# Moving the sliding-window and cross-attention transpose copies from VectorE to ScalarE, and re-spacing the filler work inside the attention loops

A Trainium2 kernel in raw Bass, reviewed for correctness before it was run.

## The reference

~~~python
import math
import jax, jax.numpy as jnp
from jax import lax
import numpy as np
D_MODEL = 1024
BATCH = 1
SEQ = 512
DEPTH = 1
MEM_LEN = 256
ROPE_THETA = 10000.0
RMS_EPS = 1e-6
Q_BLOCK = 128
MLA_HEADS = 8
MLA_NOPE = 64
MLA_ROPE = 32
MLA_V = 64
MLA_Q_RANK = 256
MLA_KV_RANK = 128
SWA_HEADS = 8
SWA_KV_HEADS = 2
SWA_HEAD_DIM = 64
SWA_WINDOW = 128
XA_HEADS = 4
XA_HEAD_DIM = 128
N_EXPERTS = 32
TOP_K = 4
D_EXPERT = 1024
SWIGLU_ALPHA = 1.702
SWIGLU_LIMIT = 7.0
MOE_BLOCK = 128
N_BRANCHES = 3
COL_MLA_Q = MLA_Q_RANK
COL_MLA_KV = MLA_KV_RANK
COL_MLA_KR = MLA_ROPE
COL_SWA_Q = SWA_HEADS * SWA_HEAD_DIM
COL_SWA_K = SWA_KV_HEADS * SWA_HEAD_DIM
COL_SWA_V = SWA_KV_HEADS * SWA_HEAD_DIM
COL_XA_Q = XA_HEADS * XA_HEAD_DIM
COL_GATES = N_BRANCHES * D_MODEL
IN_SPLITS = (
    COL_MLA_Q,
    COL_MLA_Q + COL_MLA_KV,
    COL_MLA_Q + COL_MLA_KV + COL_MLA_KR,
    COL_MLA_Q + COL_MLA_KV + COL_MLA_KR + COL_SWA_Q,
    COL_MLA_Q + COL_MLA_KV + COL_MLA_KR + COL_SWA_Q + COL_SWA_K,
    COL_MLA_Q + COL_MLA_KV + COL_MLA_KR + COL_SWA_Q + COL_SWA_K + COL_SWA_V,
    COL_MLA_Q + COL_MLA_KV + COL_MLA_KR + COL_SWA_Q + COL_SWA_K + COL_SWA_V + COL_XA_Q,
)
D_IN_PROJ = COL_MLA_Q + COL_MLA_KV + COL_MLA_KR + COL_SWA_Q + COL_SWA_K + COL_SWA_V + COL_XA_Q + COL_GATES
kernel_name = "hybrid_mla_swa_xattn_moe_layer"
def rms_norm(x, g):
    xf = x.astype(jnp.float32)
    y = xf * lax.rsqrt(jnp.mean(xf * xf, axis=-1, keepdims=True) + RMS_EPS)
    return (y * g.astype(jnp.float32)).astype(x.dtype)
def rope(x, positions):
    d = x.shape[-1]
    inv_freq = ROPE_THETA ** (-jnp.arange(0, d, 2, dtype=jnp.float32) / d)
    ang = positions.astype(jnp.float32)[..., None] * inv_freq
    cos = jnp.cos(ang)[:, :, None, :]
    sin = jnp.sin(ang)[:, :, None, :]
    xf = x.astype(jnp.float32)
    x1, x2 = xf[..., : d // 2], xf[..., d // 2:]
    out = jnp.concatenate([x1 * cos - x2 * sin, x2 * cos + x1 * sin], axis=-1)
    return out.astype(x.dtype)
def mla_attention(q, k, v):
    b, s, h, dq = q.shape
    dv = v.shape[-1]
    nb = s // Q_BLOCK
    scale = 1.0 / math.sqrt(dq)
    qb = q.reshape(b, nb, Q_BLOCK, h, dq).transpose(1, 0, 2, 3, 4)
    kpos = jnp.arange(s)
    def block(args):
        q_blk, start = args
        sc = jnp.einsum('bqhd,bkhd->bhqk', q_blk, k).astype(jnp.float32) * scale
        qpos = start + jnp.arange(Q_BLOCK)
        sc = jnp.where(kpos[None, :] <= qpos[:, None], sc, -jnp.inf)
        p = jax.nn.softmax(sc, axis=-1).astype(v.dtype)
        return jnp.einsum('bhqk,bkhd->bqhd', p, v)
    o = lax.map(block, (qb, jnp.arange(nb) * Q_BLOCK))
    return o.transpose(1, 0, 2, 3, 4).reshape(b, s, h * dv)
def swa_attention(q, k, v, sinks):
    b, s, hq, dh = q.shape
    hkv = k.shape[2]
    grp = hq // hkv
    w = SWA_WINDOW
    nb = s // w
    scale = 1.0 / math.sqrt(dh)
    qb = q.reshape(b, nb, w, hkv, grp, dh)
    kb = k.reshape(b, nb, w, hkv, dh)
    vb = v.reshape(b, nb, w, hkv, dh)
    zpad = jnp.zeros_like(kb[:, :1])
    kk = jnp.concatenate([jnp.concatenate([zpad, kb[:, :-1]], axis=1), kb], axis=2)
    vv = jnp.concatenate([jnp.concatenate([zpad, vb[:, :-1]], axis=1), vb], axis=2)
    sc = jnp.einsum('bnqhgd,bnkhd->bnhgqk', qb, kk).astype(jnp.float32) * scale
    qi = jnp.arange(w)[:, None]
    kj = jnp.arange(2 * w)[None, :]
    diff = qi + w - kj
    band = (diff >= 0) & (diff < w)
    blk_ok = (jnp.arange(nb)[:, None, None] > 0) | (kj >= w)[None]
    mask = band[None] & blk_ok
    sc = jnp.where(mask[None, :, None, None], sc, -jnp.inf)
    sink = jnp.broadcast_to(sinks.astype(jnp.float32).reshape(1, 1, hkv, grp, 1, 1),
                            sc.shape[:-1] + (1,))
    p = jax.nn.softmax(jnp.concatenate([sc, sink], axis=-1), axis=-1)[..., :-1]
    o = jnp.einsum('bnhgqk,bnkhd->bnqhgd', p.astype(v.dtype), vv)
    return o.reshape(b, s, hq * dh)
def cross_attention(q, km, vm):
    scale = 1.0 / math.sqrt(q.shape[-1])
    sc = jnp.einsum('bshd,bmhd->bhsm', q, km).astype(jnp.float32) * scale
    p = jax.nn.softmax(sc, axis=-1).astype(vm.dtype)
    o = jnp.einsum('bhsm,bmhd->bshd', p, vm)
    return o.reshape(q.shape[0], q.shape[1], -1)
def moe_ffn(xt, w_router, b_router, w_gate_up, b_gate_up, w_down, b_down):
    t, d = xt.shape
    tk = t * TOP_K
    logits = (xt @ w_router + b_router).astype(jnp.float32)
    top_vals, top_idx = lax.top_k(logits, TOP_K)
    gates = jax.nn.softmax(top_vals, axis=-1).astype(xt.dtype)
    flat_e = top_idx.reshape(-1)
    order = jnp.argsort(flat_e)
    sorted_e = flat_e[order]
    counts = jax.ops.segment_sum(jnp.ones((tk,), jnp.int32), flat_e, num_segments=N_EXPERTS)
    padded = ((counts + MOE_BLOCK - 1) // MOE_BLOCK) * MOE_BLOCK
    padded_end = jnp.cumsum(padded)
    padded_start = padded_end - padded
    group_start = jnp.cumsum(counts) - counts
    rank = jnp.arange(tk) - group_start[sorted_e]
    dest = padded_start[sorted_e] + rank
    n_blocks = -(-tk // MOE_BLOCK) + N_EXPERTS
    n_rows = n_blocks * MOE_BLOCK
    token_of_row = jnp.full((n_rows,), t, jnp.int32).at[dest].set((order // TOP_K).astype(jnp.int32))
    weight_of_row = jnp.zeros((n_rows,), xt.dtype).at[dest].set(gates.reshape(-1)[order])
    block_expert = jnp.clip(jnp.searchsorted(padded_end, jnp.arange(n_blocks) * MOE_BLOCK, side='right'),
                            0, N_EXPERTS - 1)
    xpad = jnp.concatenate([xt, jnp.zeros((1, d), xt.dtype)], axis=0)
    def expert_block(args):
        rows, e = args
        xb = xpad[rows]
        gu = xb @ w_gate_up[e] + b_gate_up[e]
        x_glu = jnp.minimum(gu[:, :D_EXPERT], SWIGLU_LIMIT)
        x_lin = jnp.clip(gu[:, D_EXPERT:], -SWIGLU_LIMIT, SWIGLU_LIMIT)
        hdn = x_glu * jax.nn.sigmoid(SWIGLU_ALPHA * x_glu) * (x_lin + 1.0)
        return hdn @ w_down[e] + b_down[e]
    y = lax.map(expert_block, (token_of_row.reshape(n_blocks, MOE_BLOCK), block_expert))
    y = y.reshape(n_rows, d) * weight_of_row[:, None]
    out = jnp.zeros((t + 1, d), xt.dtype).at[token_of_row].add(y)
    return out[:t]
def setup_inputs(seed: int = 0) -> dict:
    key = jax.random.key(seed)
    ks = jax.random.split(key, 32)
    f32 = jnp.float32
    def w(k, shape, fan_in):
        return jax.random.normal(k, shape, f32) * (fan_in ** -0.5)
    def gain(k, shape):
        return 1.0 + 0.05 * jax.random.normal(k, shape, f32)
    def bias(k, shape):
        return 0.01 * jax.random.normal(k, shape, f32)
    L = DEPTH
    return {
        "x": jax.random.normal(ks[0], (BATCH, SEQ, D_MODEL), f32),
        "mem": jax.random.normal(ks[1], (BATCH, MEM_LEN, D_MODEL), f32),
        "positions": jnp.broadcast_to(jnp.arange(SEQ, dtype=jnp.int32), (BATCH, SEQ)),
        "g_mix": gain(ks[2], (L, D_MODEL)),
        "w_in": w(ks[3], (L, D_MODEL, D_IN_PROJ), D_MODEL),
        "g_mla_q": gain(ks[4], (L, MLA_Q_RANK)),
        "w_mla_uq": w(ks[5], (L, MLA_Q_RANK, MLA_HEADS * (MLA_NOPE + MLA_ROPE)), MLA_Q_RANK),
        "g_mla_kv": gain(ks[6], (L, MLA_KV_RANK)),
        "w_mla_ukv": w(ks[7], (L, MLA_KV_RANK, MLA_HEADS * (MLA_NOPE + MLA_V)), MLA_KV_RANK),
        "w_mla_o": w(ks[8], (L, MLA_HEADS * MLA_V, D_MODEL), MLA_HEADS * MLA_V),
        "swa_sinks": 0.5 * jax.random.normal(ks[9], (L, SWA_HEADS), f32),
        "w_swa_o": w(ks[10], (L, SWA_HEADS * SWA_HEAD_DIM, D_MODEL), SWA_HEADS * SWA_HEAD_DIM),
        "g_mem": gain(ks[11], (L, D_MODEL)),
        "w_mem_kv": w(ks[12], (L, D_MODEL, 2 * XA_HEADS * XA_HEAD_DIM), D_MODEL),
        "w_xa_o": w(ks[13], (L, XA_HEADS * XA_HEAD_DIM, D_MODEL), XA_HEADS * XA_HEAD_DIM),
        "b_gate": bias(ks[14], (L, COL_GATES)),
        "w_out": w(ks[15], (L, D_MODEL, D_MODEL), D_MODEL),
        "g_ffn": gain(ks[16], (L, D_MODEL)),
        "w_router": w(ks[17], (L, D_MODEL, N_EXPERTS), D_MODEL),
        "b_router": bias(ks[18], (L, N_EXPERTS)),
        "w_gate_up": w(ks[19], (L, N_EXPERTS, D_MODEL, 2 * D_EXPERT), D_MODEL),
        "b_gate_up": bias(ks[20], (L, N_EXPERTS, 2 * D_EXPERT)),
        "w_down": w(ks[21], (L, N_EXPERTS, D_EXPERT, D_MODEL), D_EXPERT),
        "b_down": bias(ks[22], (L, N_EXPERTS, D_MODEL)),
        "g_final": gain(ks[23], (D_MODEL,)),
    }
def reference(x, mem, positions, g_mix, w_in, g_mla_q, w_mla_uq, g_mla_kv, w_mla_ukv, w_mla_o,
              swa_sinks, w_swa_o, g_mem, w_mem_kv, w_xa_o, b_gate, w_out, g_ffn,
              w_router, b_router, w_gate_up, b_gate_up, w_down, b_down, g_final):
    b, s, d = x.shape
    h = x
    for l in range(DEPTH):
        xn = rms_norm(h, g_mix[l])
        proj = xn @ w_in[l]
        cq, ckv, kr, qs, kswa, vswa, qx, gate_logits = jnp.split(proj, IN_SPLITS, axis=-1)
        q_mla = (rms_norm(cq, g_mla_q[l]) @ w_mla_uq[l]).reshape(b, s, MLA_HEADS, MLA_NOPE + MLA_ROPE)
        q_mla = jnp.concatenate([q_mla[..., :MLA_NOPE], rope(q_mla[..., MLA_NOPE:], positions)], axis=-1)
        kv_mla = (rms_norm(ckv, g_mla_kv[l]) @ w_mla_ukv[l]).reshape(b, s, MLA_HEADS, MLA_NOPE + MLA_V)
        k_rope = jnp.broadcast_to(rope(kr[:, :, None, :], positions), (b, s, MLA_HEADS, MLA_ROPE))
        k_mla = jnp.concatenate([kv_mla[..., :MLA_NOPE], k_rope], axis=-1)
        v_mla = kv_mla[..., MLA_NOPE:]
        out_mla = mla_attention(q_mla, k_mla, v_mla) @ w_mla_o[l]
        q_swa = rope(qs.reshape(b, s, SWA_HEADS, SWA_HEAD_DIM), positions)
        k_swa = rope(kswa.reshape(b, s, SWA_KV_HEADS, SWA_HEAD_DIM), positions)
        v_swa = vswa.reshape(b, s, SWA_KV_HEADS, SWA_HEAD_DIM)
        out_swa = swa_attention(q_swa, k_swa, v_swa, swa_sinks[l]) @ w_swa_o[l]
        kv_mem = rms_norm(mem, g_mem[l]) @ w_mem_kv[l]
        m = mem.shape[1]
        k_mem = kv_mem[..., : XA_HEADS * XA_HEAD_DIM].reshape(b, m, XA_HEADS, XA_HEAD_DIM)
        v_mem = kv_mem[..., XA_HEADS * XA_HEAD_DIM:].reshape(b, m, XA_HEADS, XA_HEAD_DIM)
        out_xa = cross_attention(qx.reshape(b, s, XA_HEADS, XA_HEAD_DIM), k_mem, v_mem) @ w_xa_o[l]
        gates = jax.nn.sigmoid((gate_logits + b_gate[l]).astype(jnp.float32)).astype(x.dtype)
        gates = gates.reshape(b, s, N_BRANCHES, d)
        merged = gates[:, :, 0] * out_mla + gates[:, :, 1] * out_swa + gates[:, :, 2] * out_xa
        h = h + merged @ w_out[l]
        hn = rms_norm(h, g_ffn[l]).reshape(b * s, d)
        h = h + moe_ffn(hn, w_router[l], b_router[l], w_gate_up[l], b_gate_up[l],
                        w_down[l], b_down[l]).reshape(b, s, d)
    return rms_norm(h, g_final)
_drawn_inputs = setup_inputs
def setup_inputs(seed=0):
    import zlib
    import numpy as np
    out = dict(_drawn_inputs(seed))
    spreads = {}
    factors = {'swa_sinks': 6.118, 'b_gate': 18.985, 'b_gate_up': 8.0, 'b_down': 8.0, 'g_mla_q': 3.635}
    for name, (base, spread) in spreads.items():
        noise = np.random.default_rng([zlib.crc32(name.encode()), seed]).standard_normal(out[name].shape)
        drawn = base * np.exp(spread * noise) if base else spread * noise
        out[name] = __import__('jax').numpy.asarray(drawn.astype(out[name].dtype))
    for name, factor in factors.items():
        out[name] = (out[name] * factor).astype(out[name].dtype)
    return out
~~~

## The kernel before

This version passed the check below.

Parts that the change does not touch are left out, as marked.

~~~python
from contextlib import ExitStack
import numpy as np
import concourse.bass as bass
from concourse import mybir
P = 128
ALU = mybir.AluOpType
ACT = mybir.ActivationFunctionType
AX = mybir.AxisListType
F32 = mybir.dt.float32
F32R = mybir.dt.float32r
BF16 = mybir.dt.bfloat16
I32 = mybir.dt.int32
U32 = mybir.dt.uint32
D = 1024
SEQ = 512
MEM = 256
T = SEQ // P
M = MEM // P
KT = D // P
EPS = 1e-6
THETA = 10000.0
MLA_H, NOPE, ROPE, VD = 8, 64, 32, 64
QK = NOPE + ROPE
QR, KVR = 256, 128
SWA_H, SWA_KV, SD = 8, 2, 64
GRP = SWA_H // SWA_KV
XA_H, XD = 4, 128
NE, TOPK, DE = 32, 4, 1024
ALPHA, LIMIT = 1.702, 7.0
HALF = DE // 2
CQ, CKV, CKR = 0, QR, QR + KVR
CQS = CKR + ROPE
CKS = CQS + SWA_H * SD
CVS = CKS + SWA_KV * SD
CQX = CVS + SWA_KV * SD
CG = CQX + XA_H * XD
NEG = -1e30
ROUND = 1.5 * 2.0 ** 23
TWO_PI = 2.0 * float(np.pi)
PI_A = 6.28125
PI_B = float(np.float32(TWO_PI - PI_A))
PI_C = float(TWO_PI - PI_A - PI_B)
PI_SAFE = 3.1415925
NOWHERE = float(2 ** 22)
MAX_OVER = 16
CH = 12
RING = 3
ERING = 4
RAW = 8
def make_plan():
    panels, chunks, steps = {}, [], []
    def panel(name, weight, col, n, kt, per, outs):
        ids = []
        for k0 in range(0, kt, per):
            ids.append(len(chunks))
            chunks.append((name, weight, col, n, k0, per))
        panels[name] = dict(ids=ids, per=per, n=n, outs=outs)
    def mm(name):
        p = panels[name]
        return [("mm", name, ci, oi) for ci in range(len(p["ids"])) for oi in range(len(p["outs"]))]
    HALVED = ["P1", "P2", "P3"] + [f"{g}{b}{hf}" for g in "GO" for b in range(2) for hf in range(2)]
    panel("MK", "w_mem_kv", 0, 512, KT, 4, [(m, 0, 512) for m in range(M)])
    panel("P0", "w_in", 0, CQS, KT, 4, [(t, 0, CQS) for t in range(T)])
    panel("MV", "w_mem_kv", 512, 512, KT, 4, [(m, 0, 512) for m in range(M)])
    panel("UQ", "w_mla_uq", 0, MLA_H * QK, QR // P, 2, [(t, h * 384, 384) for t in range(T) for h in range(2)])
    panel("UKV", "w_mla_ukv", 0, 1024, 1, 1, [(t, h * 512, 512) for t in range(T) for h in range(2)])
    panel("P1", "w_in", CQS, 512, KT, 4, [(t, 0, 512) for t in range(T)])
    panel("P2", "w_in", CKS, 256, KT, 8, [(t, 0, 256) for t in range(T)])
    panel("P3", "w_in", CQX, 512, KT, 4, [(t, 0, 512) for t in range(T)])
    outw = ["w_mla_o", "w_swa_o", "w_xa_o"]
    for b in range(3):
        for hf in range(2):
            panel(f"G{b}{hf}", "w_in", CG + b * D + hf * 512, 512, KT, 4, [(t, 0, 512) for t in range(T)])
            panel(f"O{b}{hf}", outw[b], hf * 512, 512, 4, 4, [(t, 0, 512) for t in range(T)])
    for hf in range(2):
        panel(f"W{hf}", "w_out", hf * 512, 512, KT, 4, [(t, 0, 512) for t in range(T)])
    units = [("mla", h, qt) for h in range(MLA_H) for qt in range(T)]
    units += [("swa", h, n) for h in range(SWA_H) for n in range(T)]
    units += [("xa", h, qt) for h in range(XA_H) for qt in range(T)]
    def attend(first, last, filler):
        filler = [x for s in filler for x in ([("begin", *s[1:]), s] if s[0] == "mm" and s[1] in HALVED else [s])]
        n = last - first + 2
        done = 0
        for i in range(n):
            if first + i < last:
                steps.append(("S", first + i))
            if i >= 1 and first + i - 1 < last:
                steps.append(("T", first + i - 1))
            if i >= 2:
                steps.append(("AV", first + i - 2))
            upto = len(filler) * (i + 1) // n
            steps.extend(filler[done:upto])
            done = upto
    steps += [("square", i) for i in range(M)] + [("norm", 0), ("split", 0)]
    steps += [("turn", "mem", m, r) for m in range(M) for r in range(2)]
    steps += [("square", M), ("square", M + 1), ("split", 1), ("square", M + 2), ("square", M + 3)]
    steps += [("norm", 1), ("split", 2)]
    steps += mm("MK")
    steps += [("turn", "x", t, r) for t in range(T) for r in range(2)]
    steps.append(("angles",))
    steps += mm("P0")
    steps.append(("norm", 2))
    steps += mm("MV")
    steps += [("turn", "kx", j) for j in range(2)]
    steps.append(("keys",))
    steps += [("turn", "c", t) for t in range(T)]
    steps += mm("UQ") + mm("UKV")
    steps += [("turn", "qm", h) for h in range(MLA_H)] + [("turn", "km", h) for h in range(MLA_H)]
    fill = mm("P1") + mm("P2") + [("turn", "qs", j) for j in range(GRP)] + mm("P3")
    fill += [("turn", "ks", 0)] + [("turn", "qx", h) for h in range(XA_H)]
    attend(0, 32, fill)
    steps += [("turn", "att", 0, t) for t in range(T)]
    attend(32, 64, mm("G00") + mm("O00") + mm("G01") + mm("O01"))
    steps += [("turn", "att", 1, t) for t in range(T)]
    attend(64, 80, mm("G10") + mm("O10") + mm("G11") + mm("O11"))
    steps += [("turn", "att", 2, t) for t in range(T)]
    steps += mm("G20") + mm("O20") + mm("G21") + mm("O21")
    steps += [("turn", "m", t, r) for t in range(T) for r in range(2)]
    w1 = mm("W1")
    steps += mm("W0")[:T] + [("late",)] + mm("W0")[T:] + w1[:T]
    for t in range(T):
        steps += [w1[T + t], ("gain", t)]
        if t >= 1:
            steps.append(("turn_h", t - 1))
        if t >= 2:
            steps.append(("logits", t - 2))
    steps += [("turn_h", T - 1), ("logits", T - 2), ("logits", T - 1)]
    plan, waiting_hi, waiting_lo = [], [], []
    for s in steps:
        plan.append(s)
        if s[0] in ("mm", "turn", "begin"):
            if waiting_hi:
                plan.append(("hi", *waiting_hi.pop(0)))
            if waiting_lo:
                lo = waiting_lo.pop(0)
                if lo:
                    plan.append(("lo", *lo))
        if s[0] == "mm":
            p = panels[s[1]]
            c = p["ids"][s[2]] + RING
            if s[3] == len(p["outs"]) - 1 and c < len(chunks):
                waiting_hi += [(c, 0), (c, 1)]
                waiting_lo += [None] * (1 + len(waiting_hi) - 2 - len(waiting_lo)) + [(c, 0), (c, 1)]
    assert not waiting_hi and not waiting_lo
    return panels, chunks, units, plan
def build_layer(nc, x, mem, positions, g_mix, w_in, g_mla_q, w_mla_uq, g_mla_kv, w_mla_ukv, w_mla_o,
                swa_sinks, w_swa_o, g_mem, w_mem_kv, w_xa_o, b_gate, w_out, g_ffn, w_router, b_router,
                w_gate_up, b_gate_up, w_down, b_down, g_final, out):
    panels, chunks, units, steps = make_plan()
    weights = dict(w_in=w_in, w_mem_kv=w_mem_kv, w_mla_uq=w_mla_uq, w_mla_ukv=w_mla_ukv,
                   w_mla_o=w_mla_o, w_swa_o=w_swa_o, w_xa_o=w_xa_o, w_out=w_out)
    NF = len(chunks)
    U = len(units)
    owner = []
    ticket_of = {}
    def ticket(key, who):
        ticket_of[key] = len(owner)
        owner.append(who)
    for s in steps:
        if s[0] == "turn":
            ticket(s, "v")
        if s[0] == "mm" and s[2] == 0:
            ticket(("out", s[1], s[3]), "a" if s[1][0] == "G" or s[1] in ("UKV",) else "v")
    for name in ("rank", "count", "GT", "ends"):
        ticket(name, "v")
    for t in range(T):
        for hf in range(2):
            ticket(("bias", t, hf), "v")
    xn_rows = nc.dram_tensor("xn_rows", [SEQ, D], F32, kind="Internal").ap()
    y_rows = nc.dram_tensor("y_rows", [SEQ * TOPK, D], F32, kind="Internal").ap()
    with ExitStack() as ctx:
        base = nc.sbuf_base
        base += (-base) % 64
        K = 1024
        def at(name, shape, dt, kb, extra=0):
            size = int(np.prod(shape[1:])) * (2 if dt == BF16 else 4)
            off = int(kb * K) + extra
            assert base + off + size <= nc.sbuf_top, (name, off, size)
            return nc.alloc_sbuf_tensor_at(name, shape, dt, offset=base + off)
        hi = [at(f"w_hi{i}", [P, 2048], F32R, kb) for i, kb in enumerate((0, 8, 16, 152))]
        lo = [at(f"w_lo{i}", [P, 2048], F32R, kb) for i, kb in enumerate((24, 32, 40, 120))]
        raw = at("w_raw", [P, RING, 2048], F32, 48)
# ... lines 183 to 191 left out
        ang_k = at("ang_k", [P, T, 48], F32, 133)
        qT = at("qT", [P, MLA_H, SEQ], F32, 104)
        kT = at("kT", [P, MLA_H, SEQ], F32, 120)
        attT_hi = at("attT_hi", [P, 4, SEQ], F32R, 104)
        attT_lo = at("attT_lo", [P, 4, SEQ], F32R, 112)
# ... lines 197 to 200 left out
        memT_lo = at("memT_lo", [P, KT, MEM], F32R, 144)
        qm = at("qm", [P, T, MLA_H, QK], F32, 136)
        km = at("km", [P, T, MLA_H, QK], F32, 148)
        att_mla = at("att_mla", [P, T, 512], F32, 136)
        gate = at("gate", [P, T, 512], F32, 136)
# ... lines 206 to 212 left out
        cT_lo = at("cT_lo", [P, 3, SEQ], F32R, 166)
        qsT = at("qsT", [P, GRP, SEQ], F32, 160)
        ksT = at("ksT", [P, SEQ], F32, 168)
        vs = at("vs", [P, T, SWA_KV * SD], F32, 170)
        kmr = at("kmr", [P, M, 512], F32, 172)
# ... lines 218 to 309 left out
        GT = at("GT", [3 * NE, SEQ], F32R, 132)
# ... lines 311 to 314 left out
        PA = [ctx.enter_context(nc.psum_tensor(f"PA{i}", [P, 512], F32)) for i in range(4)]
        SC = [ctx.enter_context(nc.psum_tensor(f"SC{i}", [P, 512], F32)) for i in range(2)]
        PTb = ctx.enter_context(nc.psum_tensor("PTb", [P, 512], F32))
        OB = ctx.enter_context(nc.psum_tensor("OB", [P, 512], F32))
        def sem(name):
            return ctx.enter_context(nc.semaphore(name))
# ... lines 321 to 358 left out
        NCONST = 12
        LATE = 8
        def unit_size(unit):
            kind, _, qt = unit
            if kind == "mla":
                return (qt + 1) * P, QK ** -0.5
            if kind == "swa":
                return (P if qt == 0 else 2 * P), SD ** -0.5
            return MEM, XD ** -0.5
        def freed(n):
            who = owner[n]
            return (free_v if who == "v" else free_a), sum(1 for w in owner[:n + 1] if w == who)
        def final_chunk(c):
            return c == panels[chunks[c][0]]["ids"][-1]
        def used_up(c):
            if final_chunk(c):
                name = chunks[c][0]
                return ticket_done, ticket_of[("out", name, len(panels[name]["outs"]) - 1)] + 1
            return used, sum(1 for d in range(c + 1) if not final_chunk(d))
        def turn_of(cc, after_another, before_another):
            if cc == 0 and after_another:
                return -2
            return cc + 1 if cc >= CH - 2 and before_another else cc
        def expert_slot(i, par):
            def slot(w):
                c = par * CH + w
                return c % RAW, i * (2 * CH // RAW) + (c // RAW + 1)
            return slot
        def further_slot(j):
            def slot(w):
                per_block = 2 if w % RAW < CH - RAW else 1
                return w % RAW, j * per_block + (NE * CH // RAW + w // RAW + 1)
            return slot
        NU = sum(1 for c in range(NF) if not final_chunk(c))
        def take(eng, key):
            n = ticket_of[key]
            if n >= 4:
                eng.wait_ge(*freed(n - 4))
            return PA[n % 4]
        def bank(key):
            return PA[ticket_of[key] % 4]
        def yk(t, k):
            m = k * T + t
            return yk_early[m // 2][:, m % 2, :] if k < TOPK - 1 else yk_last[:, t, :]
        block = ctx.enter_context(nc.Block())
        @block.sync
        def _(sp):
            def rows_load(i):
                src = mem[0, i * P:(i + 1) * P, :] if i < M else x[0, (i - M) * P:(i - M + 1) * P, :]
                sp.dma_start(rows[:, i, :], src).then_inc(rows_in[i], 16)
            def chunk_load(c):
                name, w, col, n, k0, per = chunks[c]
                src = weights[w][0, k0 * P:(k0 + per) * P, col:col + n].rearrange("(k p) n -> p k n", p=P)
                dst = raw[:, c % RING, 0:per * n].rearrange("p (k n) -> p k n", k=per)
                if c >= RING:
                    sp.wait_ge(lo_ready, c - RING + 1)
                sp.dma_start(dst, src).then_inc(raw_in[c % RING], 16)
            rows_load(0)
            rows_load(1)
            sp.dma_start(gmem_b[:, :], g_mem[0:1, :].to_broadcast([P, D])).then_inc(gmem_in, 16)
            chunk_load(0)
            rows_load(M)
            rows_load(M + 1)
# ... lines 422 to 448 left out
            def expert_load(e, cc, slot):
                dst = raw_moe[slot][:, :]
                if cc < 8:
                    hf, k0 = cc // 4, (cc % 4) * 2
                    for k in range(2):
                        src = w_gate_up[0, bass.ds(e, 1), (k0 + k) * P:(k0 + k + 1) * P, :] \
                            .rearrange("o p (s f n) -> (o p) s f n", s=2, f=2)[:, :, hf, :]
                        sp.dma_start(dst[:, k * 1024:(k + 1) * 1024].rearrange("p (s n) -> p s n", s=2),
                                     src).then_inc(moe_in[slot], 16)
                else:
                    k0 = (cc - 8) * 2
                    src = w_down[0, bass.ds(e, 1), k0 * P:(k0 + 2) * P, :].rearrange("o (k p) n -> (o p) k n", p=P)
                    sp.dma_start(dst.rearrange("p (k n) -> p k n", k=2), src).then_inc(moe_in[slot], 32)
            def pair_order(first, last):
                order = [(0, 0)] if first else []
# ... lines 464 to 610 left out
        def _(act):
            def split(c, part=None):
                size = chunks[c][5] * chunks[c][3]
                a, b = {None: (0, size), 0: (0, size // 2), 1: (size // 2, size)}[part]
                if part != 1:
                    act.wait_ge(raw_in[c % RING], 16 * (c // RING + 1))
                    if c >= RING:
                        act.wait_ge(*used_up(c - RING))
                ins = act.activation(hi[c % RING][:, a:b], raw[:, c % RING, a:b], ACT.Copy)
                if part != 0:
                    ins.then_inc(hi_ready, 1)
# ... lines 622 to 628 left out
            def angles():
# ... lines 630 to 633 left out
                act.wait_ge(bg_in, 32)
                act.activation(bg[:, :], bg_raw[:, :], ACT.Copy).then_inc(bg_hi, 1)
            roots = 0
            for s in steps:
# ... lines 638 to 646 left out
                elif s[0] == "norm":
                    roots += 1
                    act.wait_ge(var_done, roots)
                    a, b = ((0, M), (M, M + T), (8, 16))[s[1]]
                    act.activation(stat[:, a:b], stat[:, a:b], ACT.Sqrt).then_inc(root_done, 1)
                elif s[0] == "turn":
                    kind, n = s[1], ticket_of[s]
                    pb = bank(s)
                    if kind in ("mem", "x", "c", "att", "m"):
                        act.wait_ge(ticket_done, n + 1)
                        v = pb[:, :].rearrange("p (k n) -> p k n", n=P)
                        sc = 1.0
                        if kind == "mem":
                            dst = memT_hi[:, 4 * s[3]:4 * s[3] + 4, s[2] * P:(s[2] + 1) * P]
                        elif kind == "x":
                            dst = xT_hi[:, 4 * s[3]:4 * s[3] + 4, s[2] * P:(s[2] + 1) * P]
                        elif kind == "c":
                            dst, v = cT_hi[:, :, s[2] * P:(s[2] + 1) * P], v[:, 0:3, :]
                        elif kind == "att":
                            dst = attT_hi[:, :, s[3] * P:(s[3] + 1) * P]
                        else:
                            dst, sc = mT_hi[:, 4 * s[3]:4 * s[3] + 4, s[2] * P:(s[2] + 1) * P], 0.5
                        act.activation(dst, v, ACT.Copy, scale=sc).then_inc(part_hi, 1)
                elif s[0] == "mm":
                    _, name, ci, oi = s
                    p = panels[name]
                    last = ci == len(p["ids"]) - 1
                    key = ("out", name, oi)
                    if last and name == "P0":
                        act.wait_ge(ticket_done, ticket_of[key] + 1)
                        square(bank(key)[:, CQ:CQ + QR], 8 + oi)
                        square(bank(key)[:, CKV:CKV + KVR], 12 + oi)
                    elif last and name == "UKV":
                        t, half = oi // 2, oi % 2
                        act.wait_ge(ticket_done, ticket_of[key] + 1)
                        v = bank(key)[:, :].rearrange("p (h d) -> p h d", h=4)
                        act.activation(km[:, t, 4 * half:4 * half + 4, 0:NOPE], v[:, :, 0:NOPE], ACT.Copy).then_inc(row_k, 1)
                        act.activation(vm[:, t, 256 * half:256 * half + 256].rearrange("p (h d) -> p h d", h=4),
                                       v[:, :, NOPE:NOPE + VD], ACT.Copy).then_inc(free_a, 1)
                    elif last and name[0] == "G":
                        act.wait_ge(ticket_done, ticket_of[key] + 1)
                        b, hf = int(name[1]), int(name[2])
                        if (b, hf) != (0, 0):
                            prev = f"O{b}{hf - 1}" if hf else f"O{b - 1}1"
                            act.wait_ge(*freed(ticket_of[("out", prev, oi)]))
                        act.activation(gate[:, oi, :], bank(key)[:, :], ACT.Tanh, scale=0.5).then_inc(free_a, 1)
                elif s[0] == "S":
                    u = s[1]
# ... lines 695 to 706 left out
                elif s[0] == "late":
                    act.wait_ge(late_in, 16 * LATE)
                    act.activation(bb[:, :], bb_raw[:, :], ACT.Copy)
                    act.activation(bdn[:, :], bdn_raw[:, :], ACT.Copy).then_inc(biases_hi, 1)
                elif s[0] == "gain":
                    t = s[1]
# ... lines 713 to 716 left out
                elif s[0] == "turn_h":
                    t = s[1]
                    act.wait_ge(h_turned, 2 * t + 1)
                    act.activation(hgT[:, 0:4, t * P:(t + 1) * P],
                                   PTb[:, :].rearrange("p (k n) -> p k n", n=P), ACT.Copy).then_inc(hT_copied_a, 1)
                elif s[0] == "T":
                    u = s[1]
                    n, _ = unit_size(units[u])
                    act.wait_ge(t_done, u + 1)
                    if u >= 2:
                        act.wait_ge(av_done, u - 1)
                    act.activation(probsT[:, u % 2, 0:n], PTb[:, 0:n], ACT.Copy).then_inc(pt_done, 1)
            roots += 1
            act.wait_ge(var_done, roots)
# ... lines 731 to 733 left out
            for t in range(T):
                act.activation(hs[:, t, :], hs[:, t, :], ACT.Copy, scale=stat[:, 16 + t:17 + t]).then_inc(hs_ready, 1)
            for t in range(T):
                act.wait_ge(hs_ready, t + 1)
                act.dma_start(xn_rows[t * P:(t + 1) * P, :], hs[:, t, :]).then_inc(hs_stored, 16)
            def esplit(w, n, place):
                slot, (rs, loads) = w % ERING, place(w)
                act.wait_ge(moe_in[rs], loads * 32)
                act.wait_ge(used, n * CH + (NU + w - ERING + 1))
                act.activation(hi[slot][:, :], raw_moe[rs][:, :], ACT.Copy).then_inc(hi_ready, 1)
            act.wait_ge(sub_done, 1)
            act.activation(gk[:, :, :], gk[:, :, :], ACT.Exp).then_inc(gexp_done, 1)
# ... lines 746 to 752 left out
            def hidden_hi(half, n):
                act.wait_ge(ht_turned, n * 2 + half + 1)
                act.activation(hT_hi[:, 4 * half:4 * half + 4, :],
                               OB[:, :].rearrange("p (k n) -> p k n", n=P), ACT.Copy).then_inc(ht_hi, 1)
            def x_hi(par, r, n):
                act.wait_ge(xt_turned, n * 2 + r + 1)
                act.activation(exT_hi[:, par, 4 * r:4 * r + 4, :],
                               PTb[:, :].rearrange("p (k n) -> p k n", n=P), ACT.Copy).then_inc(xt_hi, 1)
            def y_copy(n, before_another):
                act.wait_ge(used, n * CH + (NU + turn_of(CH - 1, True, before_another) + 1))
                act.wait_ge(y_stored, n * 16 + 16)
                act.activation(y_sb[:, 0:512], SC[0][:, :], ACT.Copy).then_inc(y_ready, 1)
                act.activation(y_sb[:, 512:1024], SC[1][:, :], ACT.Copy).then_inc(y_ready, 1)
            def body(n, par, ahead, place, place_next=None):
                esplit(5, n, place)
# ... lines 768 to 790 left out
            x_hi(0, 1, 0)
            act.wait_ge(ticket_done, len(owner))
            esplit(3, 0, expert_slot(0, 0))
            esplit(4, 0, expert_slot(0, 0))
# ... lines 795 to 817 left out
        def _(pe):
# ... lines 819 to 836 left out
            def lhs_ready(name, oi):
# ... lines 838 to 848 left out
                pe.wait_ge(*freed(ticket_of[key]))
            def turn(s):
                kind = s[1]
                ps = take(pe, s)
# ... lines 853 to 893 left out
                elif kind == "m":
                    pe.wait_ge(*freed(ticket_of[("out", "O21", T - 1)]))
                    for j in range(4):
                        k = 4 * s[3] + j
                        last = pe.transpose(ps[:, j * P:(j + 1) * P], merged[:, s[2], k * P:(k + 1) * P], ident[:, :])
                last.then_inc(ticket_done, 1)
            def multiply(s):
                kind, name, ci, oi = s
# ... lines 902 to 924 left out
                if final:
                    last.then_inc(ticket_done, 1)
            def scores(u):
                kind, hh, qt = units[u]
# ... lines 929 to 933 left out
                if kind == "mla":
                    pe.wait_ge(*freed(ticket_of[("turn", "km", hh)]))
                    pe.matmul(ps[:, 0:n], qT[0:QK, hh, q], kT[0:QK, hh, 0:n], start=True, stop=True)
                    last = pe.matmul(ps[:, n - P:n], ident_h[:, :], mask_cur[:, :], start=False, stop=True,
                                     skip_group_check=True)
                elif kind == "swa":
                    g, j = hh // GRP, hh % GRP
                    r = slice(SD * g, SD * (g + 1))
                    pe.wait_ge(*freed(ticket_of[("turn", "ks", 0)]))
                    pe.matmul(ps[:, 0:n], qsT[r, j, q], ksT[r, (qt + 1) * P - n:(qt + 1) * P], start=True, stop=True)
                    if qt:
# ... lines 945 to 948 left out
                else:
                    pe.wait_ge(*freed(ticket_of[("turn", "qx", hh)]))
                    last = pe.matmul(ps[:, 0:n], qxT[:, hh, q], kxT[:, hh, :], start=True, stop=True)
                last.then_inc(s_done, 1)
# ... lines 953 to 1012 left out
            for t in range(T):
                for tb in range(t + 1):
                    last = pe.matmul(ps[:, t * NE:(t + 1) * NE], (below if tb == t else ones)[:, :], msk[:, tb, :],
                                     start=(tb == 0), stop=(tb == t))
            last.then_inc(ticket_done, 1)
            ps = take(pe, "count")
            for t in range(T):
                last = pe.matmul(ps[0:NE, 0:P], msk[:, t, :], ones[:, :], start=(t == 0), stop=(t == T - 1))
            last.then_inc(ticket_done, 1)
            def pick_sum(e, n):
                pe.wait_ge(pick_ready, n + 1)
# ... lines 1024 to 1106 left out
            for t in range(T):
                last = pe.transpose(ps[0:3 * NE, t * P:(t + 1) * P], gdense[:, t, :, :].rearrange("p a e -> p (a e)"),
                                    ident[:, :])
            last.then_inc(ticket_done, 1)
            pe.wait_ge(over_ready, 1)
            ps = take(pe, "ends")
            pe.matmul(ps[:, 0:NE], over[:, :], upto32[:, :], start=True, stop=True).then_inc(ticket_done, 1)
            pe.wait_ge(gt_ready, 1)
            pe.wait_ge(biases_ready, 1)
            for t in range(T):
                for hf in range(2):
                    ps = take(pe, ("bias", t, hf))
                    pe.matmul(ps[:, :], GT[:, t * P:(t + 1) * P], bdn[:, hf * 512:(hf + 1) * 512],
                              start=True, stop=True).then_inc(ticket_done, 1)
                if t % 2:
                    turn_x(t // 2, 0)
            pe.wait_ge(*freed(len(owner) - 1))
            pe.wait_ge(xt_ready, 2)
            gate_up(0, 0, 0, False)
# ... lines 1126 to 1143 left out
        def _(dve):
# ... lines 1145 to 1157 left out
            def rope(src, heads, half, freq, t, dst1, dst2, free, ready):
                s4 = src.rearrange("p h (a d) -> p h a d", a=2)
                n = heads * 2 * half
                A = ropeA[:, 0:n].rearrange("p (h a d) -> p h a d", h=heads, a=2)
                B = ropeB[:, 0:n].rearrange("p (h a d) -> p h a d", h=heads, a=2)
# ... lines 1163 to 1201 left out
            for s in steps:
# ... lines 1203 to 1241 left out
                elif s[0] == "turn":
                    kind, n = s[1], ticket_of[s]
                    pb = bank(s)
                    if kind in ("mem", "x", "c", "att", "m"):
                        n_part += 1
                        dve.wait_ge(part_hi, n_part)
                        v = pb[:, :].rearrange("p (k n) -> p k n", n=P)
                        if kind == "mem":
                            a, b = slice(4 * s[3], 4 * s[3] + 4), slice(s[2] * P, (s[2] + 1) * P)
                            dst, hp = memT_lo[:, a, b], memT_hi[:, a, b]
                        elif kind == "x":
                            a, b = slice(4 * s[3], 4 * s[3] + 4), slice(s[2] * P, (s[2] + 1) * P)
                            dst, hp = xT_lo[:, a, b], xT_hi[:, a, b]
                        elif kind == "c":
                            b = slice(s[2] * P, (s[2] + 1) * P)
                            dst, hp, v = cT_lo[:, :, b], cT_hi[:, :, b], v[:, 0:3, :]
                        elif kind == "att":
                            b = slice(s[3] * P, (s[3] + 1) * P)
                            dst, hp = attT_lo[:, :, b], attT_hi[:, :, b]
                        else:
                            a, b = slice(4 * s[3], 4 * s[3] + 4), slice(s[2] * P, (s[2] + 1) * P)
                            dst, hp = mT_lo[:, a, b], mT_hi[:, a, b]
                        if kind == "m":
                            dve.scalar_tensor_tensor(dst, v, 0.5, hp.bitcast(F32), ALU.mult, ALU.subtract).then_inc(free_v, 1)
                        else:
                            dve.tensor_tensor(dst, v, hp.bitcast(F32), ALU.subtract).then_inc(free_v, 1)
                    else:
                        dve.wait_ge(ticket_done, n + 1)
                        if kind == "kx":
                            dst, v = kxT[:, 2 * s[2]:2 * s[2] + 2, :], pb[:, :].rearrange("p (h n) -> p h n", h=2)
                        elif kind in ("qm", "km"):
                            dst, v = (qT if kind == "qm" else kT)[0:QK, s[2], :], pb[0:QK, :]
                        elif kind == "qs":
                            dst, v = qsT[:, s[2], :], pb[:, :]
                        elif kind == "ks":
                            dst, v = ksT[:, :], pb[:, :]
                        else:
                            dst, v = qxT[:, s[2], :], pb[:, :]
                        dve.tensor_copy(dst, v).then_inc(free_v, 1)
                elif s[0] == "mm":
                    _, name, ci, oi = s
                    p = panels[name]
                    final = ci == len(p["ids"]) - 1
                    key = ("out", name, oi)
                    ps = bank(key)
                    t = p["outs"][oi][0]
                    if name[0] == "G" and ci == 0 and oi == 0:
                        if gates_before is not None:
                            dve.wait_ge(*freed(ticket_of[("out", gates_before, T - 1)]))
                        gates_before = name
                        dve.tensor_scalar(sel[:, :], rowid[:, 0:1].to_broadcast([64, P]),
                                          float(int(name[1]) * 2 + int(name[2])), None, ALU.is_equal).then_inc(sel_ready, 1)
                    if final and name[0] != "G" and name != "UKV":
                        dve.wait_ge(ticket_done, ticket_of[key] + 1)
                        if name == "MK":
                            dve.tensor_copy(kmr[:, oi, :], ps[:, :]).then_inc(free_v, 1)
                        elif name == "MV":
                            dve.tensor_copy(vx[:, oi, :], ps[:, :]).then_inc(free_v, 1)
                        elif name == "P0":
                            n_sq += 2
# ... lines 1302 to 1307 left out
                        elif name == "UQ":
                            half = oi % 2
                            v = ps[:, 0:384].rearrange("p (h d) -> p h d", h=4)
                            q = qm[:, t, 4 * half:4 * half + 4, :]
                            link(dve.tensor_copy(q[:, :, 0:NOPE], v[:, :, 0:NOPE]))
                            rope(v[:, :, NOPE:QK], 4, ROPE // 2, 32, t, q[:, :, NOPE:NOPE + ROPE // 2],
                                 q[:, :, NOPE + ROPE // 2:QK], True, True)
                        elif name == "P1":
                            q = rowsB[:, t, :].rearrange("p (j g a d) -> p g j a d", j=GRP, g=SWA_KV, a=2)
# ... lines 1317 to 1325 left out
                        elif name == "P3":
                            dve.tensor_copy(rowsB[:, t, :], ps[:, :]).then_inc(free_v, 1)
                        elif name[0] == "O":
                            b, hf = int(name[1]), int(name[2])
                            dve.wait_ge(*freed(ticket_of[("out", f"G{b}{hf}", t)]))
                            m = merged[:, t, hf * 512:(hf + 1) * 512]
                            if b == 0:
                                dve.scalar_tensor_tensor(m, gate[:, t, :], 1.0, ps[:, :], ALU.add, ALU.mult).then_inc(free_v, 1)
                            else:
                                gated = (ropeA, ropeB)[t % 2]
                                link(dve.scalar_tensor_tensor(gated[:, :], gate[:, t, :], 1.0, ps[:, :], ALU.add, ALU.mult))
                                dve.tensor_tensor(m, m, gated[:, :], ALU.add).then_inc(free_v, 1)
                        elif name[0] == "W":
                            hf = int(name[1])
                            dve.wait_ge(h_in, 16)
                            m = h[:, t, hf * 512:(hf + 1) * 512]
                            dve.tensor_tensor(m, m, ps[:, :], ALU.add).then_inc(free_v, 1)
                elif s[0] == "S":
                    u = s[1]
# ... lines 1345 to 1369 left out
                elif s[0] == "AV":
# ... lines 1371 to 1380 left out
                    dve.wait_ge(av_done, u + 1)
                    dve.tensor_scalar(dst, OB[:, 0:width], r, None, ALU.mult).then_inc(o_done, 1)
            dve.wait_ge(sq_done, n_sq + T)
            roots += 1
# ... lines 1385 to 1412 left out
            link(dve.tensor_reduce(val_e[:, :, :], by_expert(tmp512), AX.X, ALU.add))
            dve.wait_ge(ticket_done, ticket_of["rank"] + 1)
            dve.wait_ge(mask_ready, 1)
            ins = dve.scalar_tensor_tensor(rank_e[:, :, :], bank("rank")[:, 0:T * NE].rearrange("p (t e) -> p t e", t=T),
                                           1.0, msk[:, :, :], ALU.add, ALU.mult)
            ins.then_inc(free_v, 1)
            dve.wait_ge(*freed(ticket_of["rank"]))
            dve.tensor_scalar(rank_e[:, :, :], rank_e[:, :, :], -1.0, None, ALU.add).then_inc(mask_ready, 1)
# ... lines 1421 to 1460 left out
            dve.tensor_copy(gdense[:, :, 1:3, :], gdense[:, :, 0:1, :].to_broadcast([P, T, 2, NE])).then_inc(gd_ready, 1)
            dve.wait_ge(ticket_done, ticket_of["count"] + 1)
            cnt = bank("count")[0:NE, 0:P]
            link(dve.tensor_scalar(over[:, :], cnt, float(P), None, ALU.is_gt))
# ... lines 1465 to 1468 left out
            dve.sem_inc(over_ready, 1)
            dve.wait_ge(ticket_done, ticket_of["GT"] + 1)
            link(dve.tensor_copy(GT[:, :], bank("GT")[0:3 * NE, :]))
            link(dve.tensor_tensor(GT[NE:2 * NE, :], bank("GT")[NE:2 * NE, :], GT[NE:2 * NE, :].bitcast(F32), ALU.subtract))
            dve.sem_inc(free_v, 1)
            dve.sem_inc(gt_ready, 1)
            dve.wait_ge(ticket_done, ticket_of["ends"] + 1)
            link(dve.tensor_copy(ends[:, :], bank("ends")[:, 0:NE]))
            dve.sem_inc(free_v, 1)
# ... lines 1478 to 1528 left out
            for t in range(T):
                for hf in range(2):
                    key = ("bias", t, hf)
                    dve.wait_ge(ticket_done, ticket_of[key] + 1)
                    m = h[:, t, hf * 512:(hf + 1) * 512]
                    dve.tensor_tensor(m, m, bank(key)[:, :], ALU.add).then_inc(free_v, 1)
                if t % 2:
                    x_lo(0, t // 2, 0)
# ... lines 1537 to 1594 left out
_INS = ["x", "mem", "positions", "g_mix", "w_in", "g_mla_q", "w_mla_uq", "g_mla_kv", "w_mla_ukv", "w_mla_o",
        "swa_sinks", "w_swa_o", "g_mem", "w_mem_kv", "w_xa_o", "b_gate", "w_out", "g_ffn", "w_router",
        "b_router", "w_gate_up", "b_gate_up", "w_down", "b_down", "g_final"]
def kernel(**inputs):
# ... lines 1599 to 1604 left out
    for name in _INS:
        a = _np.ascontiguousarray(inputs[name])
        arrays[f"in_{name}"] = a
        args.append(nc.dram_tensor(f"in_{name}", a.shape, _mybir.dt.from_np(a.dtype), kind="ExternalInput").ap())
    out = nc.dram_tensor("out", (1, SEQ, D), F32, kind="ExternalOutput").ap()
# ... lines 1610 to 1613 left out
~~~

## The change

The nine PSUM transposes that produce `qsT`, `ksT` and `qxT` are copied to SBUF by ScalarE instead of VectorE, which relieves VectorE during the MLA attention stretch. Ticket ownership moves with them, so `freed` points every consumer at `free_a`, and a shared helper `turned` gives destination and source to whichever engine copies. The filler in `attend` is now spread by cost, a transpose counting 1 and a matmul step 3. The four transposes of the sliding-window output become filler of the cross-attention loop, so its first scores start before them.

~~~diff
--- before.py
+++ after.py
@@ -46,8 +46,9 @@
 CH = 12
 RING = 3
 ERING = 4
 RAW = 8
+BY_SCALAR = ("qs", "ks", "qx")
 def make_plan():
     panels, chunks, steps = {}, [], []
     def panel(name, weight, col, n, kt, per, outs):
         ids = []
@@ -80,16 +81,17 @@
     def attend(first, last, filler):
         filler = [x for s in filler for x in ([("begin", *s[1:]), s] if s[0] == "mm" and s[1] in HALVED else [s])]
         n = last - first + 2
         done = 0
+        reached = [sum(1 if s[0] == "turn" else 3 for s in filler[:j + 1]) for j in range(len(filler))]
         for i in range(n):
             if first + i < last:
                 steps.append(("S", first + i))
             if i >= 1 and first + i - 1 < last:
                 steps.append(("T", first + i - 1))
             if i >= 2:
                 steps.append(("AV", first + i - 2))
-            upto = len(filler) * (i + 1) // n
+            upto = sum(1 for c in reached if c <= reached[-1] * (i + 1) // n)
             steps.extend(filler[done:upto])
             done = upto
     steps += [("square", i) for i in range(M)] + [("norm", 0), ("split", 0)]
     steps += [("turn", "mem", m, r) for m in range(M) for r in range(2)]
@@ -110,10 +112,9 @@
     fill += [("turn", "ks", 0)] + [("turn", "qx", h) for h in range(XA_H)]
     attend(0, 32, fill)
     steps += [("turn", "att", 0, t) for t in range(T)]
     attend(32, 64, mm("G00") + mm("O00") + mm("G01") + mm("O01"))
-    steps += [("turn", "att", 1, t) for t in range(T)]
-    attend(64, 80, mm("G10") + mm("O10") + mm("G11") + mm("O11"))
+    attend(64, 80, [("turn", "att", 1, t) for t in range(T)] + mm("G10") + mm("O10") + mm("G11") + mm("O11"))
     steps += [("turn", "att", 2, t) for t in range(T)]
     steps += mm("G20") + mm("O20") + mm("G21") + mm("O21")
     steps += [("turn", "m", t, r) for t in range(T) for r in range(2)]
     w1 = mm("W1")
@@ -157,9 +158,9 @@
         ticket_of[key] = len(owner)
         owner.append(who)
     for s in steps:
         if s[0] == "turn":
-            ticket(s, "v")
+            ticket(s, "a" if s[1] in BY_SCALAR else "v")
         if s[0] == "mm" and s[2] == 0:
             ticket(("out", s[1], s[3]), "a" if s[1][0] == "G" or s[1] in ("UKV",) else "v")
     for name in ("rank", "count", "GT", "ends"):
         ticket(name, "v")
@@ -396,8 +397,15 @@
                 eng.wait_ge(*freed(n - 4))
             return PA[n % 4]
         def bank(key):
             return PA[ticket_of[key] % 4]
+        def turned(s):
+            kind, i, pb = s[1], s[2], bank(s)
+            if kind == "kx":
+                return kxT[:, 2 * i:2 * i + 2, :], pb[:, :].rearrange("p (h n) -> p h n", h=2)
+            if kind in ("qm", "km"):
+                return (qT if kind == "qm" else kT)[0:QK, i, :], pb[0:QK, :]
+            return {"qs": qsT[:, i, :], "ks": ksT[:, :], "qx": qxT[:, i % XA_H, :]}[kind], pb[:, :]
         def yk(t, k):
             m = k * T + t
             return yk_early[m // 2][:, m % 2, :] if k < TOPK - 1 else yk_last[:, t, :]
         block = ctx.enter_context(nc.Block())
@@ -666,8 +674,11 @@
                             dst = attT_hi[:, :, s[3] * P:(s[3] + 1) * P]
                         else:
                             dst, sc = mT_hi[:, 4 * s[3]:4 * s[3] + 4, s[2] * P:(s[2] + 1) * P], 0.5
                         act.activation(dst, v, ACT.Copy, scale=sc).then_inc(part_hi, 1)
+                    elif kind in BY_SCALAR:
+                        act.wait_ge(ticket_done, n + 1)
+                        act.activation(*turned(s), ACT.Copy).then_inc(free_a, 1)
                 elif s[0] == "mm":
                     _, name, ci, oi = s
                     p = panels[name]
                     last = ci == len(p["ids"]) - 1
@@ -1264,21 +1275,11 @@
                         if kind == "m":
                             dve.scalar_tensor_tensor(dst, v, 0.5, hp.bitcast(F32), ALU.mult, ALU.subtract).then_inc(free_v, 1)
                         else:
                             dve.tensor_tensor(dst, v, hp.bitcast(F32), ALU.subtract).then_inc(free_v, 1)
-                    else:
+                    elif kind not in BY_SCALAR:
                         dve.wait_ge(ticket_done, n + 1)
-                        if kind == "kx":
-                            dst, v = kxT[:, 2 * s[2]:2 * s[2] + 2, :], pb[:, :].rearrange("p (h n) -> p h n", h=2)
-                        elif kind in ("qm", "km"):
-                            dst, v = (qT if kind == "qm" else kT)[0:QK, s[2], :], pb[0:QK, :]
-                        elif kind == "qs":
-                            dst, v = qsT[:, s[2], :], pb[:, :]
-                        elif kind == "ks":
-                            dst, v = ksT[:, :], pb[:, :]
-                        else:
-                            dst, v = qxT[:, s[2], :], pb[:, :]
-                        dve.tensor_copy(dst, v).then_inc(free_v, 1)
+                        dve.tensor_copy(*turned(s)).then_inc(free_v, 1)
                 elif s[0] == "mm":
                     _, name, ci, oi = s
                     p = panels[name]
                     final = ci == len(p["ids"]) - 1
~~~

## The check

The check is the build for the chip, then a run in the instruction-level simulator with its race detector on. The run must end, and the outputs must be finite and agree with the reference within bounds. The ways it can end:

A. it passes
B. a data race: two accesses to the same memory (SBUF, PSUM or DRAM) that nothing orders, a PSUM bank conflict among them
C. a semaphore race: a wait that different increments can meet, or an increment or clear that is not ordered with a wait and can change what the wait sees
D. deadlock or hang: instructions wait on each other for ever, whether the build finds the cycle, the simulator stops, or the run times out
E. NaN or inf turns up in an output or on the way
F. wrong values: finite, but they differ from the reference by more than the check allows
G. a read of memory that was never written or still holds another tile's data, or an access out of bounds
H. the build refuses the kernel: no space, an operand or instruction that the hardware rules do not allow, or a check of the builder such as low-precision accumulation
I. the chip stops the program with an error

## The review, before the run

**Semaphore counts.** `freed(n)` derives both semaphore and value from `owner`, and the ticket line, the ScalarE branch and the VectorE exclusion all test the same `BY_SCALAR`. The ScalarE-owned tickets run UKV 8, qs 4, ks 1, qx 4, then the G panels. The scores of "swa" therefore wait for `free_a` 13, and those of "xa" for 14 to 17. ScalarE makes these increments in ticket order: UKV has one chunk, and a G panel opens its four tickets with no other ScalarE ticket among them. VectorE skips these nine turns, so `free_v` matches its shorter list. Safe.

**PA banks.** `take` waits for `freed(n - 4)`. qs0..3 follow the four P2 outputs and wait on `free_v`. The four "att" 0 turns follow qx0..3 and wait on `free_a` before overwriting banks that ScalarE reads. Safe.

**Ordering that VectorE program order used to give.** `qsT` (160–168 KB) and `ksT` (168–170) overlie at least `cT_lo` (166–172). ScalarE writes only after `act.wait_ge(ticket_done, n + 1)`, and TensorE reaches that increment after all UQ and UKV matmuls. VectorE's earlier writes are ordered through the waits TensorE already made on `free_v`. The address of `qxT` is not shown, but its turn must follow the P3 evacuation, so the same chain covers it.

**`rowsB`.** TensorE reads it in the qs turns, then VectorE overwrites it for P3. VectorE no longer waits on the qs tickets. It still waits for `ticket_of[key] + 1` of a P3 output, a later ticket, so the transposes have finished.

**`vs`, `kxT`, `vx`.** The score waits on ks and qx no longer imply VectorE progress. TensorE has already waited on P2's `free_v` through the qs `take`. The "c" turns waited for MV and kx in the same way. Safe.

**Turn "att" 1 inside the xa loop.** Filler weight is 4 + 48·3 = 148 over n = 18 trips. Trip 0 admits cost up to 8: all four turns and one "begin". They follow S 64 and precede AV 64, which comes on trip 2. Even if the xa output shared memory with the swa output, VectorE writes it after `dve.wait_ge(av_done, u + 1)`, hence after the transposes. AV 63 lies in the previous `attend`, so its `o_done` comes from an earlier step. `attT_hi` and `attT_lo` are rewritten after the O01 matmuls, by TensorE order.

**"begin" apart from its "mm".** On trip 0 the begin of G10 is now separated from its mm by S 65 and T 64, while VectorE writes `sel` at the mm step. If "begin" waited on `sel_ready`, this would deadlock. The passing version already split G00 that way: 48·1//34 = 1 item on trip 0 of `attend(32, 64)`. That loop's spacing is unchanged, since its items all cost 3.

**Weight ring.** The order of turn, begin and mm steps is the same as before, so the "hi" and "lo" steps keep their places relative to them. Only the S, T and AV steps move among them.

**Deadlock.** ScalarE, TensorE and VectorE walk one plan. ScalarE's new wait is for a transpose at the same step, which needs P1, P2 or P3 evacuations from earlier steps. The last trip gives `reached[-1] * n // n`, so no filler is dropped.

**Shapes and operands.** `turned` builds its dictionary eagerly. For qs and qx, `i` is 0..3, valid in both four-slot tiles, and ks uses 0. qm and km, with `i` up to 7, return earlier. `act.activation(*turned(s), ACT.Copy)` has the form already used for `km`. ScalarE may read PSUM and write SBUF, as the Trainium skill's PSUM page states.

**Numerics.** The copy is unscaled and fp32 to fp32, like the ScalarE copies that already feed `km`.

**Least trust:** the unshown addresses of `qxT` and of the swa and xa outputs, and the unshown "att" branch of TensorE's `turn`, now executed after S 64.

Chances: A 89, B 4, C 1, D 3, E 0.5, F 1, G 0.5, H 1, I 0.
Forecast: A.

## The result

The version passed the check.

## An earlier try

An earlier version of this change deadlocked:

~~~text
DeadlockException: Deadlock detected!
simulate(): machine quiescent with 19 timeline(s) still parked — deadlock:
  core 0 I-1008: parked on SemWait { wait: SyncWait { sync_type: semaphore, id: 128, ant_name: Some("free_v"), wait_mode: sem_ge_imm, wait_value: Some(98), wait_reg: None }, receive_overhead_ns: 35 }
  core 0 I-1009: parked on DeviceAcquire { device: Engine { engine: Pool, component: WAIT_STAGE }, role: OTHER, parts: DeviceParts { mask: 65535, mode: 0 } }
  core 0 I-1010: parked on DeviceAcquire { device: Engine { engine: Pool, component: WAIT_STAGE }, role: OTHER, parts: DeviceParts { mask: 65535, mode: 0 } }
  core 0 I-1011: parked on DeviceAcquire { device: Engine { engine: Pool, component: WAIT_STAGE }, role: OTHER, parts: DeviceParts { mask: 65535, mode: 0 } }
  core 0 I-1012: parked on DeviceAcquire { device: Engine { engine: Pool, component: WAIT_STAGE }, role: OTHER, parts: DeviceParts { mask: 65535, mode: 0 } }
  core 0 I-1014: parked on DeviceAcquire { device: Engine { engine: Pool, component: WAIT_STAGE }, role: OTHER, parts: DeviceParts { mask: 65535, mode: 0 } }
[cut]
~~~

From that version to this one:

~~~diff
--- before.py
+++ after.py
@@ -101,27 +101,27 @@
     steps += [("turn", "x", t, r) for t in range(T) for r in range(2)]
     steps.append(("angles",))
     steps += mm("P0")
     steps.append(("norm", 2))
     steps += mm("MV")
     steps += [("turn", "kx", j) for j in range(2)]
     steps.append(("keys",))
     steps += [("turn", "c", t) for t in range(T)]
     steps += mm("UQ") + mm("UKV")
-    steps += [("turn", kind, 0) for kind in ("qm", "km")]
+    steps += [("turn", "qm", h) for h in range(MLA_H)] + [("turn", "km", h) for h in range(MLA_H)]
     fill = mm("P1") + mm("P2") + [("turn", "qs", j) for j in range(GRP)] + mm("P3")
     fill += [("turn", "ks", 0)] + [("turn", "qx", h) for h in range(XA_H)]
-    fill = [x for h in range(1, MLA_H) for x in [("turn", "qm", h), ("turn", "km", h), *fill[h - 1:h]]] + fill[MLA_H - 1:]
     attend(0, 32, fill)
-    attend(32, 64, [("turn", "att", 0, t) for t in range(T)] + mm("G00") + mm("O00") + mm("G01") + mm("O01"))
+    steps += [("turn", "att", 0, t) for t in range(T)]
+    attend(32, 64, mm("G00") + mm("O00") + mm("G01") + mm("O01"))
     attend(64, 80, [("turn", "att", 1, t) for t in range(T)] + mm("G10") + mm("O10") + mm("G11") + mm("O11"))
-    steps += mm("G20") + [("turn", "att", 2, t) for t in range(T)]
-    steps += mm("O20") + mm("G21") + mm("O21")
+    steps += [("turn", "att", 2, t) for t in range(T)]
+    steps += mm("G20") + mm("O20") + mm("G21") + mm("O21")
     steps += [("turn", "m", t, r) for t in range(T) for r in range(2)]
     w1 = mm("W1")
     steps += mm("W0")[:T] + [("late",)] + mm("W0")[T:] + w1[:T]
     for t in range(T):
         steps += [w1[T + t], ("gain", t)]
         if t >= 1:
             steps.append(("turn_h", t - 1))
         if t >= 2:
             steps.append(("logits", t - 2))
~~~

## Which parts matter

Each of these was run through the same check:

- the change without its part at lines 670 to 1280 (from `elif s[0] == "mm":`) of the kernel before: deadlocked ("DeadlockException: Deadlock detected! / simulate(): machine quiescent with 18 timeline(s) still parked — deadlock: /   core 0 I-1008: parked on SemWait { wait: SyncWait { sync_type: semaphore, id: 128, ant_name: Some("free_v"), wait_mode: sem_ge_imm, wait_value: Some(98), wait_reg: None }, receive_overhead_ns: 35 }")

## Why

The change holds because three lists still agree: who owns a ticket, who pays for it, and the order in which tickets open and close.

**Owner and payer.** `freed(n)` reads `owner` and gives the semaphore of ticket n's engine with the number of that engine's tickets up to n. The ticket line gives the `BY_SCALAR` turns to "a", the new ScalarE branch ends in `.then_inc(free_a, 1)`, and VectorE skips them through `elif kind not in BY_SCALAR:`.

The run without the part at lines 670 to 1280 shows what happens when only the first of these moves. In plan order UQ has tickets 26 to 33, UKV 34 to 41, qm 42 to 49, km 50 to 57, P1 58 to 61, P2 62 to 65, qs 66 to 69 and P3 70 to 73.

P3's first output needs the bank of ticket 66, so `take` asks for `free_a` 9. ScalarE has paid 8, all for UKV. Its next payment in code order belongs to G00, tickets 83 to 86, which TensorE computes only after P3. TensorE stops at P3, while VectorE pays `free_v` for copies that it no longer owns.

The printed wait, `free_v` at 98, is not part of that knot. Ninety-eight is the number of "v" tickets up to the last output of O21, far downstream. Under the old ownership it would be 107.

**Order of closing.** `free_v`, `free_a` and `ticket_done` are plain counts, so a wait is sure to name the right event only if tickets close in the order in which they opened. A panel of two chunks opens its tickets (four for P1 and the G panels) on its first chunk and closes them on its second. No other ticket that closes before them may fall in between.

The earlier try broke this. Its filler ran qm1, km1, P1 out 0, qm2, km2, P1 out 1, qm3, km3, P1 out 2, qm4, all on P1's first chunk. There P1 out 0 is ticket 46, qm3 is 50 and qm4 is 53.

VectorE reaches its qm3 copy first and waits for `ticket_done` 51. Before qm4, TensorE has paid 46 for tickets 0 to 45, then 4 for qm2, km2, qm3 and km3, which makes 50. TensorE's qm4 then asks `take` for ticket 49, which is `free_v` 42. VectorE has paid 34 through UQ plus six for qm0, km0, qm1, km1, qm2 and km2, which makes 40. Each waits for the other, at qm4 at the latest; lines left out may stop TensorE sooner.

The counts were wrong before that as well. TensorE's qm3 asks for `free_v` 39, meant for P1 out 0. The copy of qm2 supplies it, while P1 out 0 still holds a partial sum in that bank.

The version that passed puts all qm and km turns before P1. Its only turns moved into filler, the four "att" 1 turns, stand ahead of G10's first chunk and after O01 has closed.

**Memory.** ScalarE writes `qsT`, `ksT` and `qxT` after `act.wait_ge(ticket_done, n + 1)`, which TensorE raises after its earlier reads of overlaid tiles. The sliding-window and cross-attention scores wait through `freed`, which now names `free_a`. The race detector was on and found nothing.

**Not settled.** The earlier try also moved the "att" 0 and "att" 2 turns. No run separates them, so whether either would hold alone is not run. The new spacing without the move to ScalarE, and the reverse, are not run.

## On a chip

The simulator pass leaves open whether ScalarE copies are faster here: the Trainium skill's VectorE page gives ScalarE a larger fixed cost per PSUM-to-SBUF copy (172 cycles at 1.2 GHz against 120 at 0.96 GHz), though the same formulas at 512 fp32 columns come to about 570 ns against 658, and no timing is shown. The skill's PSUM page says that two engines on one bank and quadrant at once raise an error on the chip; against that the moved copies rest on the kernel's `freed` and `ticket_done` waits.

## The review in hindsight

The forecast was right. The deciding step was the first one: `freed` takes semaphore and value from `owner`, and the ticket line, the ScalarE branch and the VectorE exclusion test the same set. The run without the ScalarE branch and the VectorE exclusion deadlocked, which shows that the change needs this agreement.

One gap is real. The review checked closing order for ScalarE's tickets ("a G panel opens its four tickets with no other ScalarE ticket among them"), but did not spell it out for `free_v` and `ticket_done`; its weight-ring line, that turn, begin and mm steps keep their order, implies it. For the moved "att" 1 turns it worked out the first trip and looked at memory and `sel`. It did not say that the turns must not fall between a panel's first and second chunk. The list in `attend(64, 80, ...)` shows that they come first. That is the condition the earlier try broke, so it deserved a line of its own.

## What to carry to other kernels

When a ring of banks is guarded by counting semaphores, write down the order in which slots open and the order in which each engine pays for them, and check that they match. Work that takes a slot of the same ring, slipped between the first and last chunk of an accumulating group, and closes it before the group closes, breaks the match: a wait can be met by the wrong payment, and a later one can come up short. When a copy moves to another engine, the owner table, the new payer and the removal of the old payer must move together. The wait that a deadlock report prints first may be far downstream, so work out what its value stands for before blaming it.
